# Attention and gated convolution layer with routed experts, then final norm

A Trainium2 kernel in Tile, and a series of changes to it. Each change is traced through the code, then its result is given.

The kernel computes attention and a gated convolution, adds both to the residual `X`, routes 512 tokens over 32 experts and applies a final norm. The experts run as `units`: `select` and `gather_units` build `xg`, `gate_up` and `down` multiply it by weight chunks, and `comb` adds the result in `Yh` and `Yl` back into `X`. The units' weights arrive through `load_e` in a ring of nine slots, four of tag `ew0` and five of `ew1`, twelve chunks per expert. Before unit `MID` an `If` block computes tables for tokens beyond the slots and loops over further blocks of 64. Dependencies between tiles and the release of each slot order the engines, and PE keeps the written order in all units but the first.

## The inputs

The reference program's inputs, by name, type and shape:

~~~text
x: float32 [1, 512, 2048]
norm1: float32 [1, 2048]
w_in: float32 [1, 2048, 6144]
rel_bias: float32 [1, 16, 513]
conv_w: float32 [1, 3, 1024]
g_out_attn: float32 [1, 1024]
g_out_conv: float32 [1, 1024]
w_out: float32 [1, 2048, 2048]
norm2: float32 [1, 2048]
w_router_group: float32 [1, 2048, 4]
b_router_group: float32 [1, 4]
w_router_expert: float32 [1, 2048, 32]
b_router_expert: float32 [1, 32]
w_gate: float32 [1, 32, 2048, 512]
w_up: float32 [1, 32, 2048, 512]
w_down: float32 [1, 32, 512, 2048]
norm_final: float32 [2048]
~~~

## The kernel

This version passes the check below. Parts that the changes do not touch are left out, as marked.

~~~python
from contextlib import ExitStack
import numpy as np
import concourse.bass as bass
import concourse.tile as tile
from concourse import mybir
from concourse._compat import with_exitstack
from concourse.masks import make_identity
F32 = mybir.dt.float32
F32R = mybir.dt.float32r
BF = mybir.dt.bfloat16
I32 = mybir.dt.int32
AF = mybir.ActivationFunctionType
ALU = mybir.AluOpType
AX = mybir.AxisListType
PSUM = bass.MemoryType.PSUM
P = 128
S = 512
D = 2048
KT = D // P
NT = S // P
H = 16
DH = 64
NE = 32
NG = 4
EG = 8
SLOT = 64
NOV = 16
HEAVY = (2, 3)
LIGHT = 24
EPS = 1e-6
NEG = -1e30
_COLS = [("g1", 16), ("gout", 16), ("g2", 16), ("cw", 24), ("rb", 36),
         ("iota1", 64), ("desc", 8), ("eidx", 32), ("thr", 8), ("rev", 32), ("cap", 32)]
_OFF = {}
# ... lines 35 to 38 left out
NSM = _n
@with_exitstack
def tile_hymba_moe_layer(ctx, tc, xr, xT, smalls, wr, nf, b3, wv, wt, wo, wgu, wd, out, dbg=None):
    nc = tc.nc
    dbg = dbg or {}
    def pool(stack, name, bufs=1, space=None, side="left"):
        kw = dict(name=name, bufs=bufs, reuse_waits="tile", side=side)
        if space is not None:
            kw["space"] = space
        return stack.enter_context(tc.tile_pool(**kw))
    cs = pool(ctx, "cs")
    sm = cs.tile([P, NSM], F32, name="sm")
    def smc(k):
        a, b = _OFF[k]
        return sm[:, a:b]
    ident = cs.tile([P, P], F32, name="ident")
    identb = cs.tile([P, P], BF, name="identb")
    tri = cs.tile([P, P], BF, name="tri")
    onesb = cs.tile([P, P], BF, name="onesb")
    onesf = cs.tile([P, 1], F32, name="onesf")
    mhalf = cs.tile([P, 16], F32, name="mhalf")
    rs1 = cs.tile([P, NT], F32, name="rs1")
    ssq1 = cs.tile([P, NT], F32, name="ssq1")
    sac = cs.tile([P, 2 * NT], F32, name="sac")
    ssq2 = cs.tile([P, NT, 4], F32, name="ssq2")
    rs2 = cs.tile([P, NT], F32, name="rs2")
    def rsqrt(dst, src, scale, w):
        nc.vector.tensor_scalar(dst, src, scale, EPS, ALU.mult, ALU.add)
        nc.gpsimd.tensor_tensor(dst, dst, mhalf[:, 0:w], ALU.pow)
    p3p = pool(ctx, "p3p")
    P3 = p3p.tile([P, 3 * 4096], F32, name="P3")
    AT = P3[:, 0:4096].rearrange("p (c s) -> p c s", c=8)
    CT = P3[:, 4096:8192].rearrange("p (c s) -> p c s", c=8)
    PTv = P3[:, 4096:8192].rearrange("p (h j s) -> p h j s", h=2, j=4)
    V = P3[:, 8192:12288].rearrange("p (t c) -> p t c", t=NT)
    XR = P3[:, 0:8192].rearrange("p (t c) -> p t c", t=NT)
# ... lines 75 to 78 left out
    rstdB = whp.tile([P, S], F32, name="rstdB")
    accA = whp.tile([P, S], F32, name="accA")
    accC = whp.tile([P, S], F32, name="accC")
# ... lines 82 to 84 left out
    for c in (3, 2, 1, 0):
        hTc[c] = (hp.tile([P, 4, S], F32R, name=f"hTh{c}"), hp.tile([P, 4, S], F32R, name=f"hTl{c}"))
    def hT(a, kt):
        return hTc[kt // 4][a][:, kt % 4, :]
    def load_w(src, shape):
        raw = wrp.tile(shape, F32, name="raw", tag="raw", bufs=2)
        nc.sync.dma_start(raw, src)
        return raw
    def split_w(raw_slice, shape):
        hi = whp.tile(shape, F32R, name="whi", tag="whi", bufs=3)
        lo = whp.tile(shape, F32R, name="wlo", tag="wlo", bufs=3)
        nc.scalar.copy(hi, raw_slice)
        nc.vector.tensor_tensor(lo, raw_slice, hi.bitcast(F32), ALU.subtract)
        return hi, lo
# ... lines 99 to 105 left out
    xTr = ip.tile([P, KT, S], F32, name="xTr")
# ... lines 107 to 116 left out
    def load_x(c):
        h = 2 if c == 0 else 4
        for o in range(4 * c, 4 * c + 4, h):
            nc.sync.dma_start(xTr[:, o:o + h, :], xT[:, o:o + h, :])
            if o == 0:
                raw0 = wrp.tile([P, 4, S], F32, name="raw", tag="raw", bufs=2)
# ... lines 123 to 130 left out
    def rstd1():
        for t in range(NT):
            nc.sync.dma_start(XR[:, t, :], xr[:, t, :])
        for t in range(NT):
            nc.scalar.activation(xTr[:, 4 * t:4 * t + 4, :].rearrange("p a b -> p (a b)"), XR[:, t, :],
                                 AF.Square, accum_out=ssq1[:, t:t + 1])
        rsqrt(rs1, ssq1, 1.0 / D, NT)
        rp = psT.tile([P, S], F32, name="pst", tag="pst")
        for t in range(NT):
            nc.tensor.transpose(rp[:, P * t:P * t + P], rs1[:, t:t + 1].to_broadcast([P, P]), ident)
        nc.vector.tensor_copy(rstdB, rp)
    PASS = ((0, 0), (0, 1), (1, 0))
    fill = []
    def run_fill(n):
        for _ in range(min(n, len(fill))):
            fill.pop(0)()
    def drain_fill():
        run_fill(len(fill))
    def proj_v(b):
        ps = [pp.tile([P, S], F32, name="pp", tag="pp") for _ in range(NT)]
# ... lines 151 to 166 left out
    def proj_t(hb, nfill=None):
        ps = [pp.tile([P, S], F32, name="pp", tag="pp") for _ in range(2)]
# ... lines 169 to 191 left out
    FR = (1, 1, 1, 2)
    LAG = 3
    def attn_unit(bt3, l1, r1, r2, i):
        n = P * (i + 1)
        s = psS.tile([P, S], F32, name="s", tag="s")
# ... lines 197 to 199 left out
        pt = ap.tile([P, S], F32, name="pt", tag="pt", bufs=4)
        mx = ap.tile([P, 1], F32, name="mx", tag="mx", bufs=6)
        rsum = ap.tile([P, 1], F32, name="rsum", tag="rsum", bufs=6)
# ... lines 203 to 208 left out
    def attn_tr(pt, i, par):
        n = P * (i + 1)
        tp = psT.tile([P, S], F32, name="pst", tag="pst")
        for j in range(i + 1):
            nc.tensor.transpose(tp[:, P * j:P * j + P], pt[:, P * j:P * j + P], ident)
        nc.scalar.copy(PTv[:, par, 0:i + 1, P * i:P * i + P],
                       tp[:, 0:n].rearrange("p (j s) -> p j s", j=i + 1))
    def attn_pv(ct):
        pv = psV.tile([P, S], F32, name="pv", tag="pv")
        for j in range(NT):
            for par in range(2):
                hd = 2 * ct + par
                nc.tensor.matmul(pv[DH * par:DH * par + DH, P * j:S], V[:, j, DH * hd:DH * hd + DH],
                                 PTv[:, par, j, P * j:S], start=j == 0, stop=j == NT - 1)
        sq = ap.tile([P, S], F32, name="sq", tag="tmp", bufs=2)
        nc.scalar.copy(AT[:, ct, :], pv)
        nc.scalar.activation(sq, pv, AF.Square)
        nc.gpsimd.tensor_tensor(accA, accA, sq, ALU.add)
    def attention(g, L1, R1, R2):
        seq = []
        for c in range(2):
            ct = 2 * g + c
            bts = []
            for par in range(2):
                bt3 = ap.tile([P, S], F32, name="bt3", tag="bt3", bufs=3)
# ... lines 234 to 249 left out
    for g in range(4):
        L1, R1, R2 = [], [], []
        ps = proj_t(g, FR)
        for c in range(2):
            tmp = ap.tile([P, S], F32, name="tmp", tag="tmp", bufs=2)
            nc.vector.scalar_tensor_tensor(tmp, ps[c], DH ** -0.5, rstdB, ALU.mult, ALU.mult)
            la = ap.tile([P, S], F32R, name="L1", tag="L1", bufs=4)
            lb = ap.tile([P, S], F32R, name="L1", tag="L1", bufs=4)
# ... lines 258 to 264 left out
        for c in range(2):
            tmp = ap.tile([P, S], F32, name="tmp", tag="tmp", bufs=2)
            nc.vector.tensor_tensor(tmp, ps[c], rstdB, ALU.mult)
            for par in range(2):
                lo, hi = 64 * par, 64 * par + 64
                r1 = ap.tile([P, S], F32R, name="R1", tag="R1", bufs=4)
                r2 = ap.tile([P, S], F32R, name="R2", tag="R2", bufs=4)
# ... lines 272 to 279 left out
    for hb in range(4):
        us, ys = [], []
        ps = proj_t(8 + hb, FR)
        for c in range(2):
            u = ap.tile([P, S], F32, name="u", tag="u", bufs=2)
# ... lines 285 to 287 left out
        for c in range(2):
            ct = 2 * hb + c
            z = ap.tile([P, S + 2], F32, name="z", tag="tmp", bufs=2)
            y = ap.tile([P, S], F32, name="y", tag="R2", bufs=4)
            cg = ap.tile([P, S], F32, name="cg", tag="pt", bufs=4)
# ... lines 293 to 300 left out
        for c in range(2):
            ct = 2 * hb + c
            bg = ap.tile([P, S], F32, name="bg", tag="pt", bufs=4)
            sq = ap.tile([P, S], F32, name="sqc", tag="pt", bufs=4)
# ... lines 305 to 315 left out
    X = xp.tile([P, NT, D], F32, name="X")
    bt = pool(ctx, "bt")
    def load_b():
        for t in range(NT):
            nc.sync.dma_start(X[:, t, :], xr[:, t, :])
        nc.sync.dma_start(wrr, wr)
        nc.vector.tensor_tensor(wrr, wrr, smc("g2").unsqueeze(2).to_broadcast([P, KT, 64]), ALU.mult)
    wrr = bt.tile([P, KT, 64], F32, name="wrr", tag="wrr", bufs=1)
# ... lines 324 to 328 left out
    for pl, mm, nm in ((mcp, mC, "mC"), (map_, mA, "mA")):
        for c in (3, 2, 1, 0):
            mm[c] = (pl.tile([P, 2, S], F32R, name=f"{nm}h{c}"), pl.tile([P, 2, S], F32R, name=f"{nm}l{c}"))
# ... lines 332 to 336 left out
    psP = pool(psPs, "psP", bufs=6, space=PSUM)
    def mix_split(src, mm, o, ct):
        g = gout[:, o + ct:o + ct + 1]
        hi, lo = (m[:, ct % 2, :] for m in mm[ct // 2])
        nc.scalar.activation(hi, src[:, ct, :], AF.Copy, scale=g)
        nc.vector.scalar_tensor_tensor(lo, src[:, ct, :], g, hi.bitcast(F32), ALU.mult, ALU.subtract)
    for ct in range(8):
        mix_split(AT, mA, 0, ct)
    def norms():
        sps = psR.tile([P, 2 * NT], F32, name="tr", tag="tr")
        for k, acc in enumerate((accA, accC)):
            for t in range(NT):
                nc.tensor.matmul(sps[:, 4 * k + t:4 * k + t + 1], acc[:, P * t:P * t + P], onesf,
                                 start=True, stop=True)
        nc.vector.tensor_copy(sac, sps)
        rsqrt(sac, sac, 1.0 / 1024, 8)
        for ct in range(8):
            mix_split(CT, mC, 8, ct)
    lgp = psL.tile([64, S], F32, name="lgp", tag="lg")
    def out_half(db, k, m):
        ps = [psP.tile([P, S], F32, name="po", tag="po") for _ in range(NT)]
# ... lines 358 to 372 left out
        for t in range(NT):
            xs = X[:, t, S * db:S * db + S]
            nc.vector.scalar_tensor_tensor(xs, ps[t], sac[:, 4 * k + t:4 * k + t + 1], xs, ALU.mult, ALU.add)
    RING = 9
    er = [None, None]
    nload = [0]
    chunks = {}
    def load_e(src):
        k = 0 if nload[0] % RING < 4 else 1
        nload[0] += 1
        t = er[k].tile([P, 2048], F32, name=f"ew{k}", tag=f"ew{k}", bufs=(4, 5)[k])
        nc.sync.dma_start(t, src)
        return t
    def prefetch(e, lo=0, hi=12):
        srcs = [wgu[e, c] for c in range(8)] + [wd[e, c] for c in range(4)]
        chunks.setdefault(e, []).extend(load_e(s) for s in srcs[lo:hi])
    def split3(db, t):
        sl = slice(S * db, S * db + S)
        r1 = bt.tile([P, S], F32, name="r1", tag="r1", bufs=1)
        nc.scalar.copy(parts[0][:, t, sl], X[:, t, sl])
        nc.vector.tensor_tensor(r1, X[:, t, sl], parts[0][:, t, sl], ALU.subtract)
        nc.scalar.copy(parts[1][:, t, sl], r1)
        nc.gpsimd.tensor_tensor(parts[2][:, t, sl], r1, parts[1][:, t, sl], ALU.subtract)
    def sumsq(db, t):
        junk = bt.tile([P, S], F32, name="junk", tag="junk", bufs=1)
        nc.scalar.activation(junk, X[:, t, S * db:S * db + S], AF.Square, accum_out=ssq2[:, t, db:db + 1])
    for db in range(3):
        out_half(db, 0, mA)
        out_half(db, 1, mC)
        for t in range(NT):
            sumsq(db, t)
        for q in range(4):
            kt = 4 * db + q
            tr = psR.tile([P, S], F32, name="tr", tag="tr")
            for t in range(NT):
                nc.tensor.transpose(tr[:, P * t:P * t + P], X[:, t, P * kt:P * kt + P], ident)
            xt = bt.tile([P, S], F32, name="x1T", tag="x1T", bufs=2)
            nc.scalar.copy(xt, tr)
            nc.tensor.matmul(lgp, wrr[:, kt, :], xt, start=kt == 0, stop=kt == 11)
        for t in range(NT):
            split3(db, t)
    out_half(3, 0, mA)
    mixAs.close()
# ... lines 416 to 421 left out
    prefetch(0, 4, 9)
    wk = pool(ctx, "wk")
    rstack = ExitStack()
    rtp = pool(rstack, "rtp")
    lgT = rtp.tile([64, S], F32, name="lgT")
    nc.scalar.copy(lgT, lgp)
    lg3 = psP.tile([64, S], F32, name="lg3", tag="po")
    for t in range(NT):
        tr = psP.tile([P, 4, P], F32, name="tr3", tag="po")
        for q in range(4):
            nc.tensor.transpose(tr[:, q, :], X[:, t, P * (12 + q):P * (13 + q)], ident)
        xt = bt.tile([P, 4, P], F32, name="x1T", tag="x1T", bufs=2)
        sumsq(3, t)
        if t < 2:
            sq_last = nc.scalar.copy(xt, tr)
        else:
            nc.vector.tensor_copy(xt, tr)
        for q in range(4):
            nc.tensor.matmul(lg3[:, P * t:P * t + P], wrr[:, 12 + q, :], xt[:, q, :],
                             start=q == 0, stop=q == 3)
        nc.vector.tensor_tensor(lgT[:, P * t:P * t + P], lgT[:, P * t:P * t + P], lg3[:, P * t:P * t + P], ALU.add)
    psPs.close()
    def rt(shape, name, dt=F32, keep=False):
        return (wk if keep else rtp).tile(shape, dt, name=name)
    lps = psR.tile([P, NT, 64], F32, name="tr", tag="tr")
# ... lines 447 to 453 left out
    if "lg" in dbg:
        nc.sync.dma_start(dbg["lg"], lg)
    def first_max(src, n, nm):
        m = rt([P, NT], nm + "m")
        o = rt([P, NT, n], nm + "o")
        d = smc("desc")[:, 8 - n:8].unsqueeze(1).to_broadcast([P, NT, n])
        v = rt([P, NT], nm + "v")
        nc.vector.tensor_reduce(m, src, AX.X, ALU.max)
        nc.vector.tensor_tensor(o, src, m.unsqueeze(2).to_broadcast([P, NT, n]), ALU.is_equal)
        nc.vector.tensor_tensor(o, o, d, ALU.mult)
        nc.vector.tensor_reduce(v, o, AX.X, ALU.max)
        nc.vector.tensor_tensor(o, o, v.unsqueeze(2).to_broadcast([P, NT, n]), ALU.is_equal)
        return o, m
# ... lines 467 to 495 left out
    OH = rt([P, NT, NE], "OH", BF)
    nc.vector.tensor_tensor(OH, OHk[0], OHk[1], ALU.add)
    rkp = psL.tile([P, NT, NE], F32, name="rkp", tag="lg")
# ... lines 499 to 503 left out
    RK = rt([P, NT, NE], "RK", keep=True)
# ... lines 505 to 509 left out
    def select(rkcols, n, w=SLOT):
        Sm = wk.tile([P, NT, n * w], BF, name="Sm", tag="Sm", bufs=2)
        nc.vector.tensor_tensor(Sm.rearrange("p t (e s) -> p t e s", e=n),
                                iota1[:, 0:w].unsqueeze(1).unsqueeze(1).to_broadcast([P, NT, n, w]),
                                rkcols.unsqueeze(3).to_broadcast([P, NT, n, w]), ALU.is_equal)
        return Sm
    def gather_units(Sm, w):
        xg = wk.tile([P, KT, w], F32, name="xg", tag="xg", bufs=2)
        box = []
        def unit(kt):
            if kt % 4 == 0:
                box.append(psX.tile([P, 4, w], F32, name="xps", tag="gx", bufs=3))
            ps = box[-1]
            n = 0
            for pt in parts:
                for t in range(NT):
                    nc.tensor.matmul(ps[:, kt % 4, :], pt[:, t, P * kt:P * kt + P], Sm[:, t, :],
                                     start=n == 0, stop=n == 11)
                    n += 1
            if kt % 4 == 3:
                nc.vector.tensor_tensor(xg[:, kt - 3:kt + 1, :], ps,
                                        g2b[:, kt - 3:kt + 1].unsqueeze(2).to_broadcast([P, 4, w]), ALU.mult)
        return xg, [lambda kt=kt: unit(kt) for kt in range(KT)]
    todo = []
    def run(n):
        for _ in range(min(n, len(todo))):
            todo.pop(0)()
    def gate_up(xg, offs, ch, nf_, pre=None):
        pss = [psX.tile([P, S], F32, name="gu", tag="gx", bufs=3) for _ in offs]
        for c in range(8):
            w = ch[c].rearrange("p (j g f) -> p j g f", j=2, g=2)
            if pre is not None:
                pre(c)
            for j in range(2):
                kt = 2 * c + j
                for o, ps in zip(offs, pss):
                    for g in range(2):
                        nc.tensor.matmul(ps[64 * g:64 * g + 64, :], xg[:, kt, o:o + SLOT], w[:, j, g, :],
                                         start=kt == 0, stop=kt == KT - 1)
            run(nf_ if isinstance(nf_, int) else nf_[c])
        return pss
    def act1(ps, rcol):
        sg = bt.tile([SLOT, S], F32, name="sg", tag="junk", bufs=1)
        a = bt.tile([SLOT, S], F32, name="a", tag="r1", bufs=1)
        nc.scalar.activation(sg, ps[0:64, :], AF.Silu, scale=rcol[0:64])
        nc.vector.scalar_tensor_tensor(a, ps[64:128, :], rcol[64:128], sg, ALU.mult, ALU.mult)
        return a
    def act2(a):
        tp = psM.tile([P, 4, SLOT], F32, name="mp", tag="cb", bufs=3)
        for f in range(4):
            nc.tensor.transpose(tp[:, f, :], a[:, P * f:P * f + P], ident[0:64, 0:64])
        aT = wk.tile([P, 4, SLOT], F32, name="aT", tag="aT", bufs=2)
        nc.scalar.copy(aT, tp)
        return aT
    def down(halves, ch, Yh, Yl, nf_, post=None):
        for db in range(4):
            w = ch[8 + db].rearrange("p (f c) -> p f c", f=4)
            for aT, wcol, r0 in halves:
                ps = psX.tile([P, 256], F32, name="dn", tag="dn", bufs=2)
                for f in range(4):
                    for hh in range(2):
                        nc.tensor.matmul(ps[64 * hh:64 * hh + 64, :], aT[:, f, :], w[:, f, 256 * hh:256 * hh + 256],
                                         start=f == 0, stop=f == 3)
                for hh in range(2):
                    c0 = 512 * db + 256 * hh
                    src = ps[64 * hh:64 * hh + 64, :]
                    wc = wcol[64 * hh:64 * hh + 64]
                    nc.scalar.activation(Yh[r0:r0 + 64, c0:c0 + 256], src, AF.Copy, scale=wc)
                    nc.vector.scalar_tensor_tensor(Yl[r0:r0 + 64, c0:c0 + 256], src, wc,
                                                   Yh[r0:r0 + 64, c0:c0 + 256].bitcast(F32), ALU.mult, ALU.subtract)
            if post is not None:
                post(db)
            run(nf_)
    def gate_up_light(xg, o, ch, nf_, pre=None):
        ps = psX.tile([P, S], F32, name="gu", tag="gx", bufs=3)
        for c in range(8):
            w = ch[c].rearrange("p (j g f) -> p j g f", j=2, g=2)
            if pre is not None:
                pre(c)
            for j in range(2):
                for g in range(2):
                    r = 64 * j + 32 * g
                    nc.tensor.matmul(ps[r:r + 32, :], xg[:, 2 * c + j, o:o + 32], w[:, j, g, :],
                                     start=c == 0, stop=c == 7)
            run(nf_)
        return ps
    def act_light(ps, rcol):
        g2 = bt.tile([SLOT, S], F32, name="g2t", tag="x1T", bufs=2)
        gs_ = bt.tile([32, 2, S], F32, name="gsum", tag="wrr", bufs=1)
        sg = bt.tile([32, S], F32, name="sg", tag="junk", bufs=1)
        a = bt.tile([32, S], F32, name="a", tag="r1", bufs=1)
# ... lines 601 to 605 left out
        tp = psM.tile([P, 4, 32], F32, name="mp", tag="cb", bufs=3)
# ... lines 607 to 609 left out
        aT = wk.tile([P, 4, 32], F32, name="aTl", tag="aT", bufs=2)
# ... lines 611 to 613 left out
    def down_light(aT, ch, w32, Yh, Yl, r0, nf_, post=None):
        for dp in range(2):
            ps = psX.tile([P, 256], F32, name="dn", tag="dn", bufs=2)
            ws = [ch[8 + 2 * dp + b].rearrange("p (f c) -> p f c", f=4) for b in range(2)]
            for f in range(4):
                for k in range(4):
# ... lines 620 to 622 left out
            for k in range(4):
                c0 = 1024 * dp + 256 * k
                src, wc = ps[32 * k:32 * k + 32, :], w32[32 * k:32 * k + 32]
                nc.scalar.activation(Yh[r0:r0 + 32, c0:c0 + 256], src, AF.Copy, scale=wc)
                nc.vector.scalar_tensor_tensor(Yl[r0:r0 + 32, c0:c0 + 256], src, wc,
                                               Yh[r0:r0 + 32, c0:c0 + 256].bitcast(F32), ALU.mult, ALU.subtract)
            if post is not None:
                post(2 * dp)
                post(2 * dp + 1)
            run(nf_)
    def slot_t(Sm, w):
        tp = psM.tile([w, S], BF, name="mp", tag="cb", bufs=3)
        for t in range(NT):
            nc.tensor.transpose(tp[:, P * t:P * t + P], Sm[:, t, :], identb)
        ST = bt.tile([w, S], F32R, name="ST", tag="x1T", bufs=2)
        nc.vector.tensor_copy(ST, tp)
        return ST
    def comb(ST, Yh, Yl, w, t, db):
        sl = slice(S * db, S * db + S)
        cb = psM.tile([P, S], F32, name="cb", tag="cb", bufs=3)
        nc.tensor.matmul(cb, ST[:, P * t:P * t + P], Yh[0:w, sl], start=True, stop=False)
        nc.tensor.matmul(cb, ST[:, P * t:P * t + P], Yl[0:w, sl], start=False, stop=True)
        nc.vector.tensor_tensor(X[:, t, sl], X[:, t, sl], cb, ALU.add)
    def comb_units(Sm, Yh, Yl, w):
        box = []
        us = [lambda: box.append(slot_t(Sm, w))]
        for db in range(4):
            for t in range(NT):
                us.append(lambda t=t, db=db: comb(box[0], Yh, Yl, w, t, db))
        return us
    Sm = select(RK[:, :, 0:2], 2)
    xg, gu_ = gather_units(Sm, 2 * SLOT)
    with tc.issue_after(chain_end.ins):
        for t in range(NT):
            split3(3, t)
    def first(c):
        if c % 2 == 0:
            for u in gu_[2 * c:2 * c + 4]:
                u()
    chunks[0] += [load_e(wd[0, c]) for c in range(1, 4)]
    ps_first, = gate_up(xg, (0,), chunks[0], 0, first)
    wtok = rt([P, NT, NE], "wtok", keep=True)
    rhs = []
# ... lines 666 to 671 left out
    lps2 = psR.tile([P, 2, NE], F32, name="tr", tag="tr")
    for k in range(2):
# ... lines 674 to 677 left out
        rm = rtp.tile([P, NT, 2, SLOT], F32, name="rm", tag="rm", bufs=1)
        for d in range(2):
            nc.vector.tensor_tensor(rm[:, :, d, :], iota1.unsqueeze(1).to_broadcast([P, NT, SLOT]),
                                    rr.unsqueeze(2).to_broadcast([P, NT, SLOT]), ALU.is_equal)
        for t in range(NT):
            nc.tensor.matmul(lps2, rm[:, t, :, :], rhs[k][:, t, :, :],
                             start=k == 0 and t == 0, stop=k == 1 and t == NT - 1)
    WR = rt([P, 2, NE], "WR", keep=True)
    nc.vector.tensor_copy(WR, lps2)
    if "wrd" in dbg:
        nc.sync.dma_start(dbg["wrd"], WR)
        nc.sync.dma_start(dbg["RK"], RK)
    cntp = psL.tile([P, NE], F32, name="cntp", tag="lg")
    for t in range(NT):
# ... lines 692 to 696 left out
    psM = pool(ctx, "psM", space=PSUM, side="right")
    yp = pool(ctx, "yp")
    NV = NE + len(HEAVY)
    eidx, cap = smc("eidx"), smc("cap")
# ... lines 701 to 710 left out
    W32 = rt([P, NE - LIGHT], "W32", keep=True)
    Wh = rt([P, NT, len(HEAVY), 2], "Wh", keep=True)
    RKo = rt([P, NT, NOV], "RKo", keep=True)
    Wo = rt([P, NT, NOV], "Wo", keep=True)
    def sq3(ap2, a):
        return ap2.rearrange("p (a b) -> p a b", a=a)
    def pick(dst, m, row, sc, a):
        nc.vector.tensor_tensor(sc, m, row.unsqueeze(1).to_broadcast([P, a, NE]), ALU.mult)
        nc.vector.tensor_reduce(dst, sc, AX.X, ALU.add)
    def perm_matrix(m):
        nc.vector.tensor_tensor(m, rank.unsqueeze(1).to_broadcast([P, NE, NE]),
                                eidx.unsqueeze(2).to_broadcast([P, NE, NE]), ALU.is_equal)
    def order():
        ta = wk.tile([P, 2048], F32, name="ta", tag="xg", bufs=2)
        m, sc = sq3(ta[:, 0:1024], NE), sq3(ta[:, 1024:2048], NE)
        nc.vector.scalar_tensor_tensor(key, cnt, 32.0, smc("rev"), ALU.mult, ALU.add)
        nc.vector.tensor_tensor(sc, key.unsqueeze(1).to_broadcast([P, NE, NE]),
# ... lines 728 to 736 left out
        for j, h in enumerate(HEAVY):
            nc.vector.tensor_scalar(RKv[:, :, NE + j:NE + j + 1], RKv[:, :, h:h + 1], -float(SLOT), None, ALU.add)
            sch = sq3(ta[:, 1024:1024 + NT * NE], NT)
            nc.vector.tensor_tensor(sch, wtok, m[:, h:h + 1, :].to_broadcast([P, NT, NE]), ALU.mult)
            nc.vector.tensor_reduce(Wh[:, :, j, 0:1], sch, AX.X, ALU.add)
# ... lines 742 to 745 left out
        pick(npos, m, cnt, sc, NE)
        sc7 = ta[:, 1024:1024 + NE * 8].rearrange("p (a b) -> p a b", a=NE)
        nc.vector.tensor_tensor(npos, npos, cap, ALU.subtract)
        nc.vector.tensor_tensor(sc7, npos.unsqueeze(2).to_broadcast([P, NE, 8]),
# ... lines 750 to 753 left out
    def slot_values(dst, rkcol, vals):
        rm = bt.tile([P, NT, 2, SLOT], F32, name="rm", tag="r1", bufs=1)
        for d in range(2):
            nc.vector.tensor_tensor(rm[:, :, d, :], iota1.unsqueeze(1).to_broadcast([P, NT, SLOT]),
                                    rkcol.to_broadcast([P, NT, SLOT]), ALU.is_equal)
        lp = psM.tile([P, 2], F32, name="mp", tag="cb", bufs=3)
        for t in range(NT):
            nc.tensor.matmul(lp, rm[:, t, :, :], vals[:, t, :], start=t == 0, stop=t == NT - 1)
        nc.vector.tensor_copy(dst, lp)
    def ytile():
        Yh = yp.tile([P, D], F32R, name="Yh", tag="Yh", bufs=1)
        Yl = yp.tile([P, D], F32R, name="Yl", tag="Yl", bufs=1)
        return Yh, Yl
    def overflow_tables():
        ta = wk.tile([P, 2048], F32, name="ta", tag="xg", bufs=2)
        tb = wk.tile([P, 2048], F32, name="tb", tag="xg", bufs=2)
        cmp = sq3(ta[:, 0:1024], NE)
        EO, df = sq3(ta[:, 1024:1536], NOV), sq3(ta[:, 1536:2048], NOV)
        ge, mo = sq3(tb[:, 0:512], NOV), sq3(tb[:, 512:1024], NOV)
        st, ob, eo, wp = tb[:, 1024:1056], tb[:, 1056:1072], tb[:, 1072:1088], tb[:, 1088:1120]
        sc = sq3(tb[:, 0:1024], NE)
        nc.vector.tensor_tensor(cmp, eidx.unsqueeze(1).to_broadcast([P, NE, NE]),
                                eidx.unsqueeze(2).to_broadcast([P, NE, NE]), ALU.is_lt)
        pick(st, cmp, xe, cmp, NE)
        oi = eidx[:, 0:NOV].unsqueeze(2).to_broadcast([P, NOV, NE])
        nc.vector.tensor_tensor(df, oi, st.unsqueeze(1).to_broadcast([P, NOV, NE]), ALU.subtract)
        nc.vector.tensor_tensor(EO, df, xe.unsqueeze(1).to_broadcast([P, NOV, NE]), ALU.is_lt)
        nc.vector.tensor_scalar(ge, df, 0.0, None, ALU.is_ge)
        nc.vector.tensor_tensor(EO, EO, ge, ALU.mult)
        nc.vector.scalar_tensor_tensor(df, df, float(SLOT), cap.unsqueeze(1).to_broadcast([P, NOV, NE]),
                                       ALU.mult, ALU.add)
        nc.vector.tensor_tensor(df, df, EO, ALU.mult)
        nc.vector.tensor_reduce(ob, df, AX.X, ALU.add)
        pick(eo, EO, perm, df, NOV)
        nc.vector.tensor_copy(ovi, eo[0:1, :])
        for t in range(NT):
            pick(RKo[:, t, :], EO, RKv[:, t, 0:NE], mo, NOV)
            nc.vector.tensor_tensor(RKo[:, t, :], RKo[:, t, :], ob, ALU.subtract)
        perm_matrix(cmp)
        for t in range(NT):
            pick(wp, cmp, wtok[:, t, :], sc, NE)
            pick(Wo[:, t, :], EO, wp, mo, NOV)
    def overflow_block():
        e = nc.sync.value_load(ovi[0:1, 0:1], min_val=0, max_val=NE - 1)
        def chunk(src):
            t = wk.tile([P, 2048], F32, name="ch", tag="xg", bufs=2)
            nc.sync.dma_start(t, src.rearrange("o p f -> (o p) f"))
            return t
        So = select(RKo[:, :, 0:1], 1)
        xo, us = gather_units(So, SLOT)
        for u in us:
            u()
        rhs_o = wk.tile([P, NT, 2], F32, name="rhso", tag="rhso", bufs=1)
        nc.vector.tensor_copy(rhs_o[:, :, 0:1], Wo[:, :, 0:1])
        nc.vector.tensor_copy(rhs_o[:, :, 1:2], rs2.unsqueeze(2))
        wro = wk.tile([P, 2], F32, name="wro", tag="wro", bufs=1)
        slot_values(wro, RKo[:, :, 0:1], rhs_o)
        xs = bt.tile([P, KT, SLOT], F32, name="xs", tag="wrr", bufs=1)
        nc.vector.tensor_copy(xs, xo)
        class Lazy(dict):
            def __missing__(self, c):
                return chunk(wgu[bass.ds(e, 1), c] if c < 8 else wd[bass.ds(e, 1), c - 8])
        ch = Lazy()
        ps, = gate_up(xs, (0,), ch, 0)
        a = act1(ps, wro[:, 1:2])
        aT = act2(a)
        Yh, Yl = ytile()
        down([(aT, wro[:, 0:1], 0)], ch, Yh, Yl, 0)
        for u in comb_units(So, Yh, Yl, SLOT):
            u()
        tmp = wk.tile([P, NT, NOV], F32, name="shf", tag="shf", bufs=1)
        for arr in (RKo, Wo):
            nc.vector.tensor_copy(tmp[:, :, 0:NOV - 1], arr[:, :, 1:NOV])
            nc.vector.tensor_copy(arr[:, :, 0:NOV - 1], tmp[:, :, 0:NOV - 1])
        tmpi = wk.tile([1, NOV], I32, name="shi", tag="shi", bufs=1)
        nc.vector.tensor_copy(tmpi[:, 0:NOV - 1], ovi[:, 1:NOV])
        nc.vector.tensor_copy(ovi[:, 0:NOV - 1], tmpi[:, 0:NOV - 1])
    def overflow():
        nblk = nc.values_load(ctl[0:1, NE:NE + 1], min_val=0, max_val=NOV - 1,
                              skip_runtime_bounds_check_because="1024 picks fill at most 15 further blocks of 64")
        with tc.If(nblk > 0):
            overflow_tables()
            with tc.For_i(0, nblk):
                overflow_block()
    mids = [i for i in range(2, LIGHT) if i not in HEAVY]
    N = [tuple(mids[i:i + 2]) for i in range(0, len(mids), 2)]
    Hv = [(h, NE + j) for j, h in enumerate(HEAVY)]
    Q = [tuple(range(i, i + 4)) for i in range(LIGHT, NE, 4)]
    units = [(0, 1), N[0], Q[0], Hv[0], N[1], N[2]]
    MID = len(units)
    units += [Q[1], N[3], Hv[1]] + N[4:]
    loads = [c for u in units for c in u if c < NE]
    mid_load = loads.index(units[MID][0])
    regs = {}
    def load_pos(i, lo=0, hi=12):
        if i >= len(loads):
            return
        pos = loads[i]
        if pos < 2:
            e = slice(pos, pos + 1)
        else:
            if i not in regs:
                regs[i] = nc.sync.value_load(ctl[0:1, pos:pos + 1], min_val=0, max_val=NE - 1)
            e = bass.ds(regs[i], 1)
        for c in range(lo, hi):
            src = wgu[e, c] if c < 8 else wd[e, c - 8]
            chunks.setdefault(pos, []).append(load_e(src.rearrange("o p f -> (o p) f")))
    nfb = P3[:, 0:D]
    jnk = P3[:, D:D + S]
    ssf = rt([P, NT, 4], "ssf", keep=True)
    rsf = rt([P, NT], "rsf", keep=True)
    nl = 1
    prev = None
    def next_load():
        nonlocal nl
        if nl != mid_load:
            load_pos(nl)
            nl += 1
    def wcol(c):
        return WRv[:, 0, c:c + 1]
    def rcol(c):
        return WRv[:, 1, c:c + 1]
    def vcols(u):
        return RKv[:, :, u[0]:u[-1] + 1:u[1] - u[0]]
    def middle():
        nonlocal nl, mid_load
        load_pos(mid_load, 0, 8)
        overflow()
        load_pos(mid_load, 8, 12)
        nl = mid_load + 1
        mid_load = -1
    def rows(p):
        n = len(units[p])
        Sm = select(vcols(units[p]), n, P // n)
        return (Sm,) + gather_units(Sm, P)
    def late(p):
        return p == MID or units[p - 1][1] >= NE
    def step(p):
        nonlocal cur, prev
        c0, c1 = units[p][:2]
        Sm, xg, gu_ = cur
        cur = None
        last, heavy = p == len(units) - 1, c1 >= NE
        flush = p + 1 == MID
        if prev is not None:
            todo.extend(comb_units(*prev, 2 * SLOT))
            prev = None
        if p and not last and not flush and not late(p + 1):
            cur = rows(p + 1)
            todo.extend(cur[2])
        Yh, Yl = ytile()
        pre = None
        if p and late(p):
            def pre(c):
                if c % 2 == 0:
                    for u in gu_[2 * c:2 * c + 4]:
                        u()
        if len(units[p]) == 4:
            for i, c in enumerate(units[p]):
                ps = gate_up_light(xg, 32 * i, chunks[c], 1, None if i else pre)
                next_load()
                aT = act_light(ps, rcol(c))
                down_light(aT, chunks[c], W32[:, c - LIGHT:c - LIGHT + 1], Yh, Yl, 32 * i, 1)
        elif heavy:
            ps0, ps1 = gate_up(xg, (0, SLOT), chunks[c0], 2)
            next_load()
            run(1)
            aTs = [act2(act1(ps, rcol(c))) for ps, c in ((ps0, c0), (ps1, c1))]
            down([(aTs[0], wcol(c0), 0), (aTs[1], wcol(c1), SLOT)], chunks[c0], Yh, Yl, 0)
        else:
            if p == 0:
                ps = ps_first
            else:
                ps, = gate_up(xg, (0,), chunks[c0], (2, 2, 2, 2, 2, 2, 1, 1), pre)
            next_load()
            if p:
                run(5)
                aT = act2(act1(ps, rcol(c0)))
            else:
                aT = act2(act1(ps, WR[:, 1, 0:1]))
                order()
                cur = rows(1)
                todo.extend(cur[2])
            down([(aT, wcol(c0) if p else WR[:, 0, 0:1], 0)], chunks[c0], Yh, Yl, 1 if p else 0)
            if last:
                run(len(todo))
                nc.scalar.dma_start(nfb, nf.to_broadcast([P, D]))
                ST = slot_t(Sm, 2 * SLOT)
            ps, = gate_up(xg, (SLOT,), chunks[c1], (1, 1, 1, 1, 1, 1, 1, 0) if p else 2)
            next_load()
            run(len(todo))
            aT = act2(act1(ps, rcol(c1)))
            def finish(db):
                for t in range(NT):
                    comb(ST, Yh, Yl, 2 * SLOT, t, db)
                    nc.scalar.activation(jnk, X[:, t, S * db:S * db + S], AF.Square, accum_out=ssf[:, t, db:db + 1])
            down([(aT, wcol(c1), SLOT)], chunks[c1], Yh, Yl, 0, finish if last else None)
        run(len(todo))
        if flush:
            for u in comb_units(Sm, Yh, Yl, 2 * SLOT):
                u()
        elif not last:
            prev = (Sm, Yh, Yl)
    cur = (Sm, xg, gu_)
    for p in range(len(units)):
        if p == MID:
            middle()
        if cur is None:
            cur = rows(p)
        if p == 0:
            step(p)
        else:
            with tc.manual_schedule(engines={mybir.EngineType.PE}):
                step(p)
    nc.vector.tensor_reduce(rsf, ssf, AX.X, ALU.add)
    rsqrt(rsf, rsf, 1.0 / D, NT)
    for t in range(NT):
        nc.vector.scalar_tensor_tensor(X[:, t, :], X[:, t, :], rsf[:, t:t + 1], nfb, ALU.mult, ALU.mult)
        nc.sync.dma_start(out[:, t, :], X[:, t, :])
def _layout(inputs):
    f = np.float32
    g = {k: np.asarray(v) for k, v in inputs.items()}
    x = g["x"][0]
    A = {}
    A["xr"] = x.reshape(NT, P, D).transpose(1, 0, 2)
    A["xT"] = x.T.reshape(KT, P, S).transpose(1, 0, 2)
    def col(v):
        return v.reshape(-1, P).T
# ... lines 982 to 997 left out
    wr = np.concatenate([g["w_router_group"][0], g["w_router_expert"][0], np.zeros((D, 28), f)], axis=1)
    A["wr"] = wr.reshape(KT, P, 64).transpose(1, 0, 2)
    A["nf"] = g["norm_final"].reshape(1, D)
    dist = 384 + np.arange(P)[:, None] - np.arange(S)[None, :]
# ... lines 1002 to 1010 left out
    gu = np.stack([g["w_gate"][0], g["w_up"][0]], axis=2)
    A["wgu"] = gu.reshape(NE, 8, 2, P, 2, 512).transpose(0, 1, 3, 2, 4, 5).reshape(NE, 8, P, 2048)
    A["wd"] = g["w_down"][0].reshape(NE, 4, P, 4, S).transpose(0, 3, 2, 1, 4).reshape(NE, 4, P, D)
    return {k: np.ascontiguousarray(v, dtype=v.dtype) for k, v in A.items()}
_INS = ["xr", "xT", "smalls", "wr", "nf", "b3", "wv", "wt", "wo", "wgu", "wd"]
def kernel(**inputs):
# ... lines 1017 to 1019 left out
    A = _layout(inputs)
    nc = _bacc.Bacc("TRN2", target_bir_lowering=False, num_devices=1)
    arrays, args = {}, []
    for name in _INS:
        a = A[name]
        arrays[f"in_{name}_dram"] = a
        args.append(nc.dram_tensor(f"in_{name}_dram", a.shape, mybir.dt.from_np(a.dtype), kind="ExternalInput").ap())
    args.append(nc.dram_tensor("out_0_dram", (P, NT, D), F32, kind="ExternalOutput").ap())
# ... lines 1028 to 1033 left out
~~~

## The check

Each version is built for the chip and then run in the instruction-level simulator with its race detector on. The run must end, and the outputs must be finite and agree with the reference within bounds. A version can fail by a data race (a PSUM bank conflict among them), a semaphore race, a deadlock, NaN or inf, wrong values, a read of memory that it has not written, or a refusal by the build. The simulator fills memory that was never written with NaN and refuses most reads of bytes that still belong to an earlier tile. Tile gives a tile its slot at its first write; tiles of one tag take their slots in the order in which the code first writes them, while other ready work may be reordered; a deadlock over slots is found when the kernel is built.

## Change 1, to the kernel above

~~~diff
--- before.py
+++ after.py
@@ -795,10 +795,6 @@
             pick(Wo[:, t, :], EO, wp, mo, NOV)
     def overflow_block():
         e = nc.sync.value_load(ovi[0:1, 0:1], min_val=0, max_val=NE - 1)
-        def chunk(src):
-            t = wk.tile([P, 2048], F32, name="ch", tag="xg", bufs=2)
-            nc.sync.dma_start(t, src.rearrange("o p f -> (o p) f"))
-            return t
         So = select(RKo[:, :, 0:1], 1)
         xo, us = gather_units(So, SLOT)
         for u in us:
@@ -808,13 +804,9 @@
         nc.vector.tensor_copy(rhs_o[:, :, 1:2], rs2.unsqueeze(2))
         wro = wk.tile([P, 2], F32, name="wro", tag="wro", bufs=1)
         slot_values(wro, RKo[:, :, 0:1], rhs_o)
-        xs = bt.tile([P, KT, SLOT], F32, name="xs", tag="wrr", bufs=1)
-        nc.vector.tensor_copy(xs, xo)
-        class Lazy(dict):
-            def __missing__(self, c):
-                return chunk(wgu[bass.ds(e, 1), c] if c < 8 else wd[bass.ds(e, 1), c - 8])
-        ch = Lazy()
-        ps, = gate_up(xs, (0,), ch, 0)
+        ch = [load_e((wgu[bass.ds(e, 1), c] if c < 8 else wd[bass.ds(e, 1), c - 8]).rearrange("o p f -> (o p) f"))
+              for c in range(12)]
+        ps, = gate_up(xo, (0,), ch, 0)
         a = act1(ps, wro[:, 1:2])
         aT = act2(a)
         Yh, Yl = ytile()
~~~

The change makes `overflow_block` load all twelve weight chunks of its expert through `load_e` before `gate_up`, which now reads `xo` directly, with no `xs` copy. Two things are to be checked: whether `xo` keeps its `xg` slot until the last `gate_up` matmul has read it, and whether the `ew0` and `ew1` slots that the twelve loads need can be freed by readers that run before them.

Tag `xg` has two slots. `step(5)` runs with `flush` true and calls no `rows`, so both are free at `middle()`. `ta` and `tb` take them and are last read in `overflow_tables`. In `overflow_block` the tag now has one tile, `xo`, which keeps its slot through the 32 matmuls of `gate_up`. This place holds.

`load_e` cycles through four `ew0` and five `ew1` slots. Thirteen experts precede `middle()`: 156 loads, 3 modulo 9. `load_pos(mid_load, 0, 8)` takes positions 3, 4 to 8, 0 and 1, which is three `ew0` slots and all five of `ew1`. The block's twelve loads start at position 2; six go to `ew0`, so its body uses four slots and one is free. `ew1` is short too, but the first load names `ew0`.

The eight chunks are read by `gate_up_light` in `step(MID)`, which needs the `xg` tile of `rows(MID)`, written after the block's tiles of that tag. The `If` block is scheduled as one unit, so it waits for readers that wait for it.

Verdict: it deadlocks.

Result: the version deadlocked.

~~~text
DeadlockException: Deadlock detected!
Tile ew0_9708 (needed by I-9426, BassTileConditionalBlock from kernel.py::826) is waiting for a slot of tag 'ew0' (without tag= or offset=, a tile's tag is its name) of pool 'er0' (bufs=4); only 3 of that tag's slots are held (by ew0_9403, ew0_9415, ew0_9417), but this control-flow block can't start until as many are free as its body uses.
If the tiles on a line above must be live at the same time, raise bufs= for their tag or give some of them another tag.
  line 1020, in kernel: with _tile.TileContext(nc) as tc:
~~~

## Change 2, to the kernel above

~~~diff
--- before.py
+++ after.py
@@ -765,8 +765,8 @@
         Yl = yp.tile([P, D], F32R, name="Yl", tag="Yl", bufs=1)
         return Yh, Yl
     def overflow_tables():
-        ta = wk.tile([P, 2048], F32, name="ta", tag="xg", bufs=2)
-        tb = wk.tile([P, 2048], F32, name="tb", tag="xg", bufs=2)
+        ta = yp.tile([P, D], F32, name="ta", tag="Yh", bufs=1)
+        tb = yp.tile([P, D], F32, name="tb", tag="Yl", bufs=1)
         cmp = sq3(ta[:, 0:1024], NE)
         EO, df = sq3(ta[:, 1024:1536], NOV), sq3(ta[:, 1536:2048], NOV)
         ge, mo = sq3(tb[:, 0:512], NOV), sq3(tb[:, 512:1024], NOV)
@@ -795,10 +795,6 @@
             pick(Wo[:, t, :], EO, wp, mo, NOV)
     def overflow_block():
         e = nc.sync.value_load(ovi[0:1, 0:1], min_val=0, max_val=NE - 1)
-        def chunk(src):
-            t = wk.tile([P, 2048], F32, name="ch", tag="xg", bufs=2)
-            nc.sync.dma_start(t, src.rearrange("o p f -> (o p) f"))
-            return t
         So = select(RKo[:, :, 0:1], 1)
         xo, us = gather_units(So, SLOT)
         for u in us:
@@ -808,13 +804,9 @@
         nc.vector.tensor_copy(rhs_o[:, :, 1:2], rs2.unsqueeze(2))
         wro = wk.tile([P, 2], F32, name="wro", tag="wro", bufs=1)
         slot_values(wro, RKo[:, :, 0:1], rhs_o)
-        xs = bt.tile([P, KT, SLOT], F32, name="xs", tag="wrr", bufs=1)
-        nc.vector.tensor_copy(xs, xo)
-        class Lazy(dict):
-            def __missing__(self, c):
-                return chunk(wgu[bass.ds(e, 1), c] if c < 8 else wd[bass.ds(e, 1), c - 8])
-        ch = Lazy()
-        ps, = gate_up(xs, (0,), ch, 0)
+        ch = [load_e((wgu[bass.ds(e, 1), c] if c < 8 else wd[bass.ds(e, 1), c - 8]).rearrange("o p f -> (o p) f"))
+              for c in range(12)]
+        ps, = gate_up(xo, (0,), ch, 0)
         a = act1(ps, wro[:, 1:2])
         aT = act2(a)
         Yh, Yl = ytile()
@@ -835,15 +827,15 @@
             overflow_tables()
             with tc.For_i(0, nblk):
                 overflow_block()
+            for t in range(NT):
+                for db in range(4):
+                    sumsq_f(t, db)
     mids = [i for i in range(2, LIGHT) if i not in HEAVY]
     N = [tuple(mids[i:i + 2]) for i in range(0, len(mids), 2)]
     Hv = [(h, NE + j) for j, h in enumerate(HEAVY)]
     Q = [tuple(range(i, i + 4)) for i in range(LIGHT, NE, 4)]
-    units = [(0, 1), N[0], Q[0], Hv[0], N[1], N[2]]
-    MID = len(units)
-    units += [Q[1], N[3], Hv[1]] + N[4:]
+    units = [(0, 1)] + N[0:4] + [Hv[0], Q[0]] + N[4:6] + [Hv[1], Q[1]] + N[6:]
     loads = [c for u in units for c in u if c < NE]
-    mid_load = loads.index(units[MID][0])
     regs = {}
     def load_pos(i, lo=0, hi=12):
         if i >= len(loads):
@@ -858,47 +850,40 @@
         for c in range(lo, hi):
             src = wgu[e, c] if c < 8 else wd[e, c - 8]
             chunks.setdefault(pos, []).append(load_e(src.rearrange("o p f -> (o p) f")))
-    nfb = P3[:, 0:D]
-    jnk = P3[:, D:D + S]
+    nfb = None
     ssf = rt([P, NT, 4], "ssf", keep=True)
     rsf = rt([P, NT], "rsf", keep=True)
     nl = 1
     prev = None
     def next_load():
         nonlocal nl
-        if nl != mid_load:
-            load_pos(nl)
-            nl += 1
+        load_pos(nl)
+        nl += 1
+    def sumsq_f(t, db):
+        jnk = bt.tile([P, S], F32, name="jnk", tag="junk", bufs=1)
+        nc.scalar.activation(jnk, X[:, t, S * db:S * db + S], AF.Square, accum_out=ssf[:, t, db:db + 1])
     def wcol(c):
         return WRv[:, 0, c:c + 1]
     def rcol(c):
         return WRv[:, 1, c:c + 1]
     def vcols(u):
         return RKv[:, :, u[0]:u[-1] + 1:u[1] - u[0]]
-    def middle():
-        nonlocal nl, mid_load
-        load_pos(mid_load, 0, 8)
-        overflow()
-        load_pos(mid_load, 8, 12)
-        nl = mid_load + 1
-        mid_load = -1
     def rows(p):
         n = len(units[p])
         Sm = select(vcols(units[p]), n, P // n)
         return (Sm,) + gather_units(Sm, P)
     def late(p):
-        return p == MID or units[p - 1][1] >= NE
+        return units[p - 1][1] >= NE
     def step(p):
-        nonlocal cur, prev
+        nonlocal cur, prev, nfb
         c0, c1 = units[p][:2]
         Sm, xg, gu_ = cur
         cur = None
         last, heavy = p == len(units) - 1, c1 >= NE
-        flush = p + 1 == MID
         if prev is not None:
             todo.extend(comb_units(*prev, 2 * SLOT))
             prev = None
-        if p and not last and not flush and not late(p + 1):
+        if p and not last and not late(p + 1):
             cur = rows(p + 1)
             todo.extend(cur[2])
         Yh, Yl = ytile()
@@ -937,6 +922,7 @@
             down([(aT, wcol(c0) if p else WR[:, 0, 0:1], 0)], chunks[c0], Yh, Yl, 1 if p else 0)
             if last:
                 run(len(todo))
+                nfb = wk.tile([P, D], F32, name="nfb", tag="xg", bufs=2)
                 nc.scalar.dma_start(nfb, nf.to_broadcast([P, D]))
                 ST = slot_t(Sm, 2 * SLOT)
             ps, = gate_up(xg, (SLOT,), chunks[c1], (1, 1, 1, 1, 1, 1, 1, 0) if p else 2)
@@ -946,18 +932,13 @@
             def finish(db):
                 for t in range(NT):
                     comb(ST, Yh, Yl, 2 * SLOT, t, db)
-                    nc.scalar.activation(jnk, X[:, t, S * db:S * db + S], AF.Square, accum_out=ssf[:, t, db:db + 1])
+                    sumsq_f(t, db)
             down([(aT, wcol(c1), SLOT)], chunks[c1], Yh, Yl, 0, finish if last else None)
         run(len(todo))
-        if flush:
-            for u in comb_units(Sm, Yh, Yl, 2 * SLOT):
-                u()
-        elif not last:
+        if not last:
             prev = (Sm, Yh, Yl)
     cur = (Sm, xg, gu_)
     for p in range(len(units)):
-        if p == MID:
-            middle()
         if cur is None:
             cur = rows(p)
         if p == 0:
@@ -965,6 +946,7 @@
         else:
             with tc.manual_schedule(engines={mybir.EngineType.PE}):
                 step(p)
+    overflow()
     nc.vector.tensor_reduce(rsf, ssf, AX.X, ALU.add)
     rsqrt(rsf, rsf, 1.0 / D, NT)
     for t in range(NT):
~~~

The change moves `overflow` behind the last unit, reorders the units, loads overflow weights through `load_e`, and places the tables in `Yh`/`Yl` and `nfb` in an `xg` slot. Two things are to be checked: whether `ssf` holds the squares of the final `X` whether or not blocks run, and whether every `ew0`, `ew1` and `xg` slot that `overflow_block` needs is free by then.

By `run(len(todo))` in the last unit every earlier `comb` has been issued. `finish` then adds the unit's own `comb` for each (t, db) and calls `sumsq_f(t, db)`, which fills the 16 columns of `ssf`. With `nblk` at 0 nothing adds to `X` afterwards. With blocks, `sumsq_f` behind the `For_i`, still inside the `If`, stores all 16 columns again from the updated `X`. `nc.vector.tensor_reduce(rsf, ssf, AX.X, ALU.add)` is written after `overflow()`, so both paths give it the final squares.

The 32 calls of `next_load` load the 31 remaining experts and then return, and a `step` reads every chunk, so all nine ring slots come free. The block's first nine loads take four `ew0` and five `ew1` slots. Chunks 9, 10 and 11 reuse those of chunks 0, 1 and 2, which `gate_up` reads before `down` needs the later ones.

Of two `xg` slots `nfb` holds one. The last unit's `xg` ends with its second `gate_up`, and `xo` is the body's only tile of that tag, since the tables use `Yh` and `Yl`, which are free once the `comb` calls of `finish` have read them.

Verdict: it passes the check.

Result: the version passed the check.

## Change 3, on top of change 2

~~~diff
--- before.py
+++ after.py
@@ -795,6 +795,10 @@
             pick(Wo[:, t, :], EO, wp, mo, NOV)
     def overflow_block():
         e = nc.sync.value_load(ovi[0:1, 0:1], min_val=0, max_val=NE - 1)
+        def chunk(src):
+            t = wk.tile([P, 2048], F32, name="ch", tag="xg", bufs=2)
+            nc.sync.dma_start(t, src.rearrange("o p f -> (o p) f"))
+            return t
         So = select(RKo[:, :, 0:1], 1)
         xo, us = gather_units(So, SLOT)
         for u in us:
@@ -804,9 +808,13 @@
         nc.vector.tensor_copy(rhs_o[:, :, 1:2], rs2.unsqueeze(2))
         wro = wk.tile([P, 2], F32, name="wro", tag="wro", bufs=1)
         slot_values(wro, RKo[:, :, 0:1], rhs_o)
-        ch = [load_e((wgu[bass.ds(e, 1), c] if c < 8 else wd[bass.ds(e, 1), c - 8]).rearrange("o p f -> (o p) f"))
-              for c in range(12)]
-        ps, = gate_up(xo, (0,), ch, 0)
+        xs = bt.tile([P, KT, SLOT], F32, name="xs", tag="wrr", bufs=1)
+        nc.vector.tensor_copy(xs, xo)
+        class Lazy(dict):
+            def __missing__(self, c):
+                return chunk(wgu[bass.ds(e, 1), c] if c < 8 else wd[bass.ds(e, 1), c - 8])
+        ch = Lazy()
+        ps, = gate_up(xs, (0,), ch, 0)
         a = act1(ps, wro[:, 1:2])
         aT = act2(a)
         Yh, Yl = ytile()
~~~

The change restores, in the version with `overflow` at the end, the on-demand `chunk` loads under tag `xg` and the copy of `xo` into `xs`. Two things are to be checked: whether `xo` and the successive `ch` tiles can all be served by the `xg` slots left while `nfb` is live, and whether the `wrr` slot is free for `xs` in every iteration.

`nfb` is a tile of tag `xg`, which has `bufs=2`. `nc.scalar.dma_start(nfb, nf.to_broadcast([P, D]))` writes it in the last `step`, and the `scalar_tensor_tensor` of the closing loop reads it, so one slot is left at `overflow()`. A trip of `overflow_block` writes `xo` and then twelve `ch` tiles under that tag. Thirteen tiles rotate over two slots, so the body uses both. The `If` block is scheduled as one unit with nothing from outside interleaved, so both must be free before it starts: two wanted, one free.

The holder cannot finish first. The closing loop needs `rsf`, which comes from `ssf`, and `sumsq_f` rewrites `ssf` inside the block. The block waits for the slot of `nfb`, `nfb` for the closing loop, and the closing loop for the block.

The one `wrr` slot is not in the circle. `gs_` belongs to the light units, the last being unit 10 of 0 to 14, and `xs` ends with `gate_up` before each back edge. The block still never starts.

Verdict: it deadlocks.

Result: the version deadlocked.

~~~text
DeadlockException: Deadlock detected!
Tile xg_14573 (needed by I-14505, BassTileConditionalBlock from kernel.py::834) is waiting for a slot of tag 'xg' (without tag= or offset=, a tile's tag is its name) of pool 'wk' (bufs=2); only 1 of that tag's slots is held (by nfb_14296), but this control-flow block can't start until as many are free as its body uses.
If the tiles on a line above must be live at the same time, raise bufs= for their tag or give some of them another tag.
  line 1018, in kernel: with _tile.TileContext(nc) as tc:
~~~

## Change 4, to the kernel above

~~~diff
--- before.py
+++ after.py
@@ -765,8 +765,8 @@
         Yl = yp.tile([P, D], F32R, name="Yl", tag="Yl", bufs=1)
         return Yh, Yl
     def overflow_tables():
-        ta = wk.tile([P, 2048], F32, name="ta", tag="xg", bufs=2)
-        tb = wk.tile([P, 2048], F32, name="tb", tag="xg", bufs=2)
+        ta = yp.tile([P, D], F32, name="ta", tag="Yh", bufs=1)
+        tb = yp.tile([P, D], F32, name="tb", tag="Yl", bufs=1)
         cmp = sq3(ta[:, 0:1024], NE)
         EO, df = sq3(ta[:, 1024:1536], NOV), sq3(ta[:, 1536:2048], NOV)
         ge, mo = sq3(tb[:, 0:512], NOV), sq3(tb[:, 512:1024], NOV)
~~~

The change allocates the scratch tiles `ta` and `tb` of `overflow_tables` from `yp` under tags `Yh` and `Yl` instead of from `wk` under tag `xg`. Two things are to be checked: whether the last reads of the preceding unit's `Yh` and `Yl` come before the tables' first writes, and whether nothing reads `ta` or `tb` after `overflow_block` first writes its own `Yh` and `Yl`.

`step(5)` runs with `flush` true. It empties `todo` and then calls every unit of `comb_units(Sm, Yh, Yl, 2 * SLOT)`: one `slot_t` and 16 `comb`, whose 32 matmuls are the last readers of `Yh` and `Yl`. `middle()` is called in the next trip of the loop, and no `ytile()` stands between. The single slot of each tag is therefore released by those matmuls before `cmp` first writes `ta` and `st` first writes `tb`. The sizes agree as well: 2048 four-byte elements per partition in both uses.

Inside the block the last reads of the scratch are `pick(Wo[:, t, :], EO, wp, mo, NOV)` at `t` = 3, with `EO` in `ta` and `wp` and `mo` in `tb`. What leaves the tables is `ovi`, `RKo` and `Wo`, none of them a view of `ta` or `tb`, and `overflow_block` names neither scratch tile. Its `Yh` and `Yl` are first written by `down`, after the tables, and no table operation needs a product of the loop. Each slot passes on without a circle.

Verdict: it passes the check.

Result: the version passed the check.

## Change 5, on top of change 2

~~~diff
--- before.py
+++ after.py
@@ -765,8 +765,8 @@
         Yl = yp.tile([P, D], F32R, name="Yl", tag="Yl", bufs=1)
         return Yh, Yl
     def overflow_tables():
-        ta = yp.tile([P, D], F32, name="ta", tag="Yh", bufs=1)
-        tb = yp.tile([P, D], F32, name="tb", tag="Yl", bufs=1)
+        ta = wk.tile([P, 2048], F32, name="ta", tag="xg", bufs=2)
+        tb = wk.tile([P, 2048], F32, name="tb", tag="xg", bufs=2)
         cmp = sq3(ta[:, 0:1024], NE)
         EO, df = sq3(ta[:, 1024:1536], NOV), sq3(ta[:, 1536:2048], NOV)
         ge, mo = sq3(tb[:, 0:512], NOV), sq3(tb[:, 512:1024], NOV)
~~~

The change moves the scratch tiles `ta` and `tb` of `overflow_tables` from tags `Yh` and `Yl` back to tag `xg` of `wk`, with `overflow` still behind the last unit. Two things are to be checked: whether `xg` has slots for `ta` and `tb` together at that point, given the lifetime of `nfb`, and whether `overflow_block` gets `Yh` and `Yl` only after `finish` has read them.

Tag `xg` of `wk` has two slots. In the last `step`, `nc.scalar.dma_start(nfb, nf.to_broadcast([P, D]))` fills one, and the last unit's own `xg` leaves the other after its second `gate_up`. `ta` and `tb` must live together: `nc.vector.tensor_tensor(EO, EO, ge, ALU.mult)` reads `EO` from `ta` and `ge` from `tb`. The `If` block is scheduled as one unit, so it wants two free slots at its start and finds one.

The slot of `nfb` returns only when the closing loop's `scalar_tensor_tensor` has read it. That instruction also reads `rsf`, reduced from the `ssf` that `sumsq_f` rewrites inside the block, and the `X` that the block's `comb` updates. The block waits for `nfb`, `nfb` for the closing loop, and the closing loop for the block.

`Yh` and `Yl` have one slot each. The `comb` calls of `finish` are their last readers in the last unit, and `down` in `overflow_block` writes the next pair after them. That order holds, but the block is never reached.

Verdict: it deadlocks.

Result: the version deadlocked.

~~~text
DeadlockException: Deadlock detected!
Tile ta_14506 (needed by I-14505, BassTileConditionalBlock from kernel.py::826) is waiting for a slot of tag 'xg' of pool 'wk' (bufs=2); only 1 of that tag's slots is held (by nfb_14296), but this control-flow block can't start until as many are free as its body uses.
If the tiles on a line above must be live at the same time, raise bufs= for their tag or give some of them another tag.
  line 1010, in kernel: with _tile.TileContext(nc) as tc:
~~~
